# A change to a kernel

A Trainium2 kernel in raw Bass. Each change is traced through the code before it is run; then its result is given, and at the end why.

## The inputs

From the reference program:

~~~python
D_MODEL = 1024
BATCH = 1
SEQ = 256
DEPTH = 2
N_A_LAYERS = DEPTH // 2
N_B_LAYERS = DEPTH - N_A_LAYERS
EPS = 1e-6
PLE_DIM = 256
D_FF = ((8 * D_MODEL // 3 + 255) // 256) * 256
A_KEY_DIM = 128
A_HEADS = D_MODEL // A_KEY_DIM
A_VAL_DIM = D_MODEL // A_HEADS
A_WIDTH = A_HEADS * A_KEY_DIM
A_CHUNK = 64
B_HEADS = 16
B_NOPE = 128
B_ROPE = 64
B_VDIM = 128
B_Q_LORA = 512
B_KV_LORA = 256
Q_BLOCK = 128
ROPE_THETA = 10000.0
CHUNK = 64
NORM_EPS = 1e-6
SB_HEADS = 8
SB_HEAD_DIM = 64
SB_WIDTH = SB_HEADS * SB_HEAD_DIM
POOL_WINDOWS = (2, 4, 8, 16)
POOL_GROUPS = len(POOL_WINDOWS)
POOL_WIDTH = D_MODEL - SB_WIDTH
POOL_GROUP_DIM = POOL_WIDTH // POOL_GROUPS
EVEN_IN_WIDTH = 3 * SB_WIDTH + POOL_WIDTH
EVEN_MIX_WIDTH = SB_WIDTH + POOL_WIDTH
GLA_HEADS = 4
GLA_KEY_WIDTH = D_MODEL // 2
GLA_VALUE_WIDTH = D_MODEL
GLA_KEY_DIM = GLA_KEY_WIDTH // GLA_HEADS
GLA_VALUE_DIM = GLA_VALUE_WIDTH // GLA_HEADS
GLA_GATE_RANK = 16
GLA_TAU = 16.0
FFN_HIDDEN = 2816
CONV_WIDTH = 3
def setup_inputs(seed=0):
    out = dict(first_inputs(seed))
    for name, value in second_inputs(seed + 1).items():
        if name != "x":
            out[name + "_2"] = value
    return out
def setup_inputs(seed=0):
    import zlib
    import numpy as np
    out = dict(_drawn_inputs(seed))
    spreads = {}
    factors = {'a_out_gain': 3.8,
     'kv_norm_in': 8.0,
     'kv_latent_norm': 8.0,
     'b_q_norm': 8.0,
     'mix_norm_even_2': 3.008,
     'sb_q_gain_2': 8.0,
     'sb_k_gain_2': 8.0,
     'mix_norm_odd_2': 3.156,
     'gla_b_a_2': 8.0,
     'gla_o_gain_2': 6.632,
     'ffn_norm_2': 2.941,
     'ffn_conv_b_2': 5.959}
    for name, (base, spread) in spreads.items():
        noise = np.random.default_rng([zlib.crc32(name.encode()), seed]).standard_normal(out[name].shape)
        drawn = base * np.exp(spread * noise) if base else spread * noise
        out[name] = __import__('jax').numpy.asarray(drawn.astype(out[name].dtype))
    for name, factor in factors.items():
        out[name] = (out[name] * factor).astype(out[name].dtype)
    return out
~~~

## The kernel

This version passes the check below. Parts that the changes do not touch are left out, as marked.

~~~python
import numpy as np
from contextlib import ExitStack
import concourse.bass as bass
from concourse import mybir
F32 = mybir.dt.float32
F32R = mybir.dt.float32r
I32 = mybir.dt.int32
ALU = mybir.AluOpType
ACT = mybir.ActivationFunctionType
AX = mybir.AxisListType
P = 128
SEQ = 256
TB = SEQ // P
D = 1024
KD = D // P
# ... lines 16 to 23 left out
GLA_HEADS = 4
# ... lines 25 to 32 left out
LEVELS = 7
# ... lines 34 to 36 left out
        self.name, self.n, self.per, self.T, self.tiles = name, n, per, T, tiles
# ... lines 38 to 56 left out
    def mixer(name, n, proj, out, first, loop, last, opening=None):
# ... lines 58 to 79 left out
    for ph in phases:
# ... lines 81 to 138 left out
EXP_LN_SET = "natural_log_exp_and_others"
def build(nc, weights, xT, pT, positions, params, pool_w, w_a2, consts, level_mask, out, phases=PHASES):
# ... lines 141 to 143 left out
    norm_index = {}
    for ph in phases:
        if ph[1] in same_norm:
# ... lines 147 to 155 left out
    with ExitStack() as ctx:
        sems = {}
        def S(name):
            if name not in sems:
                sems[name] = ctx.enter_context(nc.semaphore(name))
            return sems[name]
        def sb(name, shape, dt=F32):
            return ctx.enter_context(nc.sbuf_tensor(name, shape, dt))
        def need(eng, name, value):
            if type(value) is int and value <= 0:
                return
            eng.wait_ge(S(name), value)
# ... lines 168 to 177 left out
        sumsq = sb("sumsq", [P, SEQ])
# ... lines 179 to 182 left out
        h_val = sb("h_val", [P, 2, SEQ])
        tmp = sb("tmp", [P, 8, SEQ])
# ... lines 185 to 203 left out
        wk = ctx.enter_context(nc.psum_tensor("wk", [P, 4, 512], F32))
# ... lines 205 to 216 left out
        def const(name, a=0, b=None):
            c0, n = CONSTS[name]
            return cst[:, c0 + a:c0 + (n if b is None else b)]
        def param(name, col=0, n=1):
            c0 = PARAMS[name][0]
            if type(col) is int:
                return par[:, c0 + col:c0 + col + n]
            return par[:, bass.ds(col + c0, n)]
        def over_tokens(ap, n):
            return ap.unsqueeze(1).to_broadcast([P, n, SEQ])
        block = ctx.enter_context(nc.Block())
        def stream_at(seg, i, k):
# ... lines 229 to 233 left out
            return b % SLOTS, i * (seg.per // SLOTS) + b // SLOTS
        def round_unit(act, seg, i, k):
            slot, turn = stream_at(seg, i, k)
            act.wait_ge(S(f"raw_landed{slot}"), turn * 16 + 16)
            need(act, "unit_used", seg.unit(i, k) - SLOTS + 1)
            n = seg.cols(k)
            nc.scalar.activation(w_hi[slot][:, 0:n], raw[slot][:, 0:n], ACT.Copy).then_inc(S("hi_ready"), 1)
        def round_next(act, seg, i, k):
            if type(i) is int:
                u = seg.unit(i, k) + SLOTS
                if u < n_units:
                    round_unit(act, *order[u])
            elif k + SLOTS < seg.per:
# ... lines 247 to 253 stand in the diff
            v.wait_ge(S("hi_ready"), seg.unit(i, k) + 1)
            nc.vector.tensor_tensor(w_lo[slot][:, 0:n], raw[slot][:, 0:n], w_hi[slot][:, 0:n].bitcast(F32),
                                    ALU.subtract).then_inc(S(f"lo_ready{slot}"), 1)
        def unit_done(eng, seg, i, k):
            eng.wait_ge(S("unit_used"), seg.unit(i, k) + 1)
        def use_tiles(pe, seg, i, first, handlers, signal=None, at_tile=None, wide=1):
            n_real = len(seg.tiles(0))
            for n, handler in enumerate(handlers):
                k, at = divmod(first + n * wide, seg.T)
                slot, turn = stream_at(seg, i, k)
                if at == 0:
                    pe.wait_ge(S(f"lo_ready{slot}"), turn + 1)
                assert at + wide <= seg.T
                cols = slice(at * P, (at + wide) * P)
# ... lines 268 to 292 left out
        def last_outputs(pe, seg, n_k):
            hs = out_tiles(n_k)
            for b in range(4):
                at = (n_k - 1) * KD + 2 * b
# ... lines 297 to 336 left out
        def before_of(name):
            at = [ph[1] for ph in phases].index(name)
            before = phases[at - 1] if at else (None, None)
            return phases[at - 2] if before[0] == "final" else before
        def x_begun(name):
            return KD - 2 if before_of(name)[0] == "ple" else 0
        def act_norm(act, name):
            nn = norm_index[name]
            if nn == 0:
                act.wait_ge(S("params_landed"), 16)
            kind = phases[[ph[1] for ph in phases].index(name)][0]
            before = before_of(name)
            outputs = before[0] in ("ffn", "conv", "hgrn", "mla", "even", "odd")
            own = [s for s in segs.values() if s.name.split(".")[0] == before[1]]
            if kind == "ple":
                round_next(act, own[-1], 0, 0)
            for k in range(x_begun(name), KD):
# ... lines 354 to 359 stand in the diff
                if same_norm[other] == name:
                    for k in range(KD):
                        act_x(act, other, k)
                        if k == 3:
                            round_next(act, segs[name], 0, 0)
            soon = kind not in ("ffn", "conv", "ple")
            if outputs and soon:
                round_next(act, own[-1], 0, 0)
# ... lines 368 to 370 left out
            if outputs and kind in ("ffn", "conv"):
                round_next(act, own[-1], 0, 0)
# ... lines 373 to 380 left out
        def norm_bank(name):
            return acc[:, 3, :] if name.startswith("ple") or name in same_norm.values() else wk[:, 3, :]
        def act_rstd_behind_final(act, name):
            nf, nn = norm_index["final"], norm_index[name]
            act.wait_ge(S("mean"), nn + 1)
# ... lines 386 to 400 left out
            nc.vector.tensor_tensor(rstd_tok[:, :], fin_r1[:, SEQ:ROWS], fin_r2[:, SEQ:ROWS], ALU.mult).then_inc(S("rstd_ready"), 2)
        def dve_final(v):
            for k in range(KD):
# ... lines 404 to 409 stand in the diff
        def act_squares(act, name):
            nn = norm_index[name]
            if name == "final":
                nc.scalar.activation(fin_squares, x[:, :, :], ACT.Square).then_inc(S("squares"), 1)
            elif behind_final(name):
                need(act, "sumsq", nn - 1)
                for k in range(KD):
                    last = nc.scalar.activation(tmp[:, k, :], x[:, k, :], ACT.Square, scale=param("final_norm", k))
                last.then_inc(S("squares"), 1)
            else:
                need(act, "sumsq", nn)
                nc.scalar.activation(tmp[:, :, :], x[:, :, :], ACT.Square).then_inc(S("squares"), 1)
        def act_rstd(act, name):
# ... lines 423 to 425 left out
            act.wait_ge(S("mean"), nn + 1)
            act.wait_ge(S("eps_ready"), 1)
            bank = norm_bank(name)
            nc.scalar.activation(ln_ms[:, :], bank[:, 0:SEQ], ACT.Ln, bias=eps[:, :]).then_inc(S("ln_mean"), 1)
            nc.scalar.activation(ln_tok[:, :], bank[:, SEQ:SEQ + 2 * TB], ACT.Ln, bias=eps[:, :]).then_inc(S("ln_mean"), 1)
# ... lines 431 to 433 left out
        def dve_rstd(v, name):
            if behind_final(name):
                dve_rstd_behind_final(v, name)
            v.wait_ge(S("rstd_ready"), 2 * norm_index[name] + 2)
        def dve_norm(v, name, update=None):
            nn = norm_index[name]
            if nn == 0:
                v.wait_ge(S("x_landed"), 16)
# ... lines 442 to 447 stand in the diff
                        update(0)
                    if k < KD - 2:
                        update(k // 2 + 1)
# ... lines 451 to 453 left out
                    for k in range(KD):
                        dve_x(v, other, k)
            if behind_final(name):
# ... lines 457 to 462 stand in the diff
                squares = fin_squares
            else:
                squares = tmp[:, :, :]
# ... lines 466 to 471 stand in the diff
            total, bank = norm_sum(name)
            if nn == 0:
                pe.wait_ge(S("consts_landed"), 16)
            pe.wait_ge(S("sumsq"), nn + 1)
            nc.tensor.matmul(bank[:, 0:SEQ], const("mean1024"), total, start=True, stop=True, skip_group_check=True)
            for b in range(TB):
                last = nc.tensor.matmul(bank[:, SEQ + 2 * b:SEQ + 2 * b + 2], total[:, b * P:b * P + P], const("mean1024", 0, 2),
                                        start=False, stop=True, skip_group_check=True)
            last.then_inc(S("mean"), 1)
# ... lines 481 to 484 left out
        for ph in phases:
# ... lines 486 to 492 left out
            if ph[0] != "final":
                own = [s for s in segs.values() if s.name.split(".")[0] == name]
# ... lines 495 to 499 left out
        def pe_ffn(pe, name):
            first, loop, last = ffn_segs(name)
            n0 = ffn_index[name] * NJ
            xs_hi, xs_lo = x_of(name)
            def up(seg, i, j, opening=False):
                for half in range(2):
                    need(pe, "up_read", 2 * (n0 + j) - 1 + half)
                    hs = []
                    for k in range(KD):
                        for n in range(2):
                            bank = wk[:, half + 2 if opening and name in same_norm else half, :]
                            hs.append(channel_tile(bank[:, n * SEQ:n * SEQ + SEQ], xs_hi[:, k, :], xs_lo[:, k, :],
                                                   start=(k == 0 and n == 0)))
                    if opening and name in same_norm:
# ... lines 514 to 518 left out
                        else:
# ... lines 520 to 522 left out
                            pe.wait_ge(S("rstd_ready"), 2 * norm_index[name] + 2)
# ... lines 524 to 550 left out
        def act_ffn(act, name, conv):
            first, loop, last = ffn_segs(name)
            n0 = ffn_index[name] * NJ
            c0 = conv_index[name] * NJ if conv else 0
            def group(j):
                if conv:
                    for half in range(2):
# ... lines 558 to 560 left out
                        for n in range(2):
                            tile = j * 2 + (22 * half + n)
                            col = (tile + 44 * conv_index[name]) * 4
                            nc.scalar.activation(cv[half][:, n, :], src[:, n, 2:258], ACT.Identity, scale=param("conv", col + 2),
                                                 bias=param("conv", col + 3)).then_inc(S("conv_last"), 1)
                    act.wait_ge(S("conv_two"), 4 * (c0 + j) + 2)
                    need(act, "h_ready", n0 + j)
                    nc.scalar.activation(ff_act, cv[4], ACT.Silu).then_inc(S("silu"), 1)
                else:
                    act.wait_ge(S("up_read"), 2 * (n0 + j) + 1)
                    need(act, "h_ready", n0 + j)
                    nc.scalar.activation(ff_act, ff_gate[:, :, 0:SEQ], ACT.Silu).then_inc(S("silu"), 1)
            def hidden(j, used, half_used=0):
# ... lines 574 to 578 left out
                nc.scalar.activation(h_hi[:, 0, :], h_val[:, 0, :], ACT.Copy).then_inc(S("h_hi_ready"), 1)
                need(act, "unit_used", used)
                nc.scalar.activation(h_hi[:, 1, :], h_val[:, 1, :], ACT.Copy).then_inc(S("h_hi_ready"), 1)
# ... lines 582 to 602 left out
        def dve_ffn(v, name, conv):
            first, loop, last = ffn_segs(name)
# ... lines 605 to 607 left out
            def group(seg, i, j, ahead=()):
                bank = banks[2:4] if seg is first and name in same_norm else banks[0:2]
# ... lines 610 to 613 left out
                else:
                    need(v, "silu", n0 + j)
                o = 2 if conv else 0
                nc.vector.tensor_tensor(ff_gate[:, :, o:o + SEQ], bank[0], over_tokens(rstd[:, :], 2), ALU.mult).then_inc(S("up_read"), 1)
                if 0 in ahead:
                    dve_rest(v, loop, j, 0)
                unit_done(v, seg, i, 31 // seg.T)
                if conv:
                    need(v, "conv_last", 4 * (c0 + j))
                    need(v, "conv_two", 4 * (c0 + j))
                need(v, "h_ready", n0 + j)
                nc.vector.tensor_tensor(ff_up[:, :, o:o + SEQ], bank[1], over_tokens(rstd[:, :], 2), ALU.mult).then_inc(S("up_read"), 1)
                if not conv:
                    for k in (1, 2):
# ... lines 628 to 633 stand in the diff
                            col = (j * 2 + (22 * half + n) + 44 * conv_index[name]) * 4
                            v.wait_ge(S("conv_last"), 4 * (c0 + j) + 2 * half + n + 1)
                            v.wait_ge(S("up_read"), 2 * (n0 + j) + 1 + half)
                            need(v, "conv_two", 4 * (c0 + j) - 4 + 2 * half + n + 1)
                            nc.vector.scalar_tensor_tensor(cv[2 + half][:, n, :], src[:, n, 1:257], param("conv", col + 1),
                                                           cv[half][:, n, :], ALU.mult, ALU.add).then_inc(S("conv_one"), 1)
                        if half == 0:
                            need(v, "silu", n0 + j)
                        else:
                            need(v, "h_ready", n0 + j)
                        for n in range(2):
                            col = (j * 2 + (22 * half + n) + 44 * conv_index[name]) * 4
                            v.wait_ge(S("conv_one"), 4 * (c0 + j) + 2 * half + n + 1)
# ... lines 647 to 653 stand in the diff
                    v.wait_ge(S("up_read"), 2 * (n0 + j) + 2)
                v.wait_ge(S("silu"), n0 + j + 1)
                need(v, "h_hi_ready", 2 * (n0 + j))
                need(v, "h_lo_ready", 2 * (n0 + j))
                nc.vector.tensor_tensor(h_val[:, :, :], ff_act, cv[5] if conv else ff_up[:, :, 0:SEQ], ALU.mult).then_inc(S("h_ready"), 1)
                for k in range(2):
                    v.wait_ge(S("h_hi_ready"), 2 * (n0 + j) + (k + 1))
                    nc.vector.tensor_tensor(h_lo[:, k, :], h_val[:, k, :], h_hi[:, k, :].bitcast(F32), ALU.subtract).then_inc(S("h_lo_ready"), 1)
                if 2 in ahead[-1:]:
                    dve_rest(v, loop, j, 2)
            if name not in same_norm:
                dve_rest(v, loop, 0, 0)
            v.wait_ge(S("rstd_ready"), 2 * norm_index[name] + 2)
            if conv:
# ... lines 668 to 677 left out
        class Steps:
            def __init__(self, sem, *names):
                self.sem, self.names = sem, names
            def done(self, ins, name):
                assert name in self.names
                ins.then_inc(S(self.sem), 1)
            def after(self, eng, i, name):
                need(eng, self.sem, i * len(self.names) + (self.names.index(name) + 1))
        def scan(out_, decay, add, first=0.0):
# ... lines 687 to 689 left out
        def take(*shape_of):
            at, out_ = 0, []
# ... lines 692 to 696 left out
        def tiles(ap, n):
            return ap.rearrange("p (n t) -> p n t", n=n)
        def mixer_segs(name):
            return [segs[f"{name}.{s}"] for s in ("proj0", "proj1", "loop", "out0", "out1")]
        def out_used(name, i):
            _, _, loop, out0, _ = mixer_segs(name)
# ... lines 703 to 708 left out
        def proj_place(name, i):
            proj0, proj1, loop, _, _ = mixer_segs(name)
            if type(i) is int and i < 2:
                return (proj0, proj1)[i], 0
            return loop, i - 2
# ... lines 714 to 744 left out
        def pe_hgrn(pe):
            proj0, _, loop, out0, out1 = mixer_segs("hgrn")
            kt, qt = tiles(hg_kt, 8), tiles(hg_qt, 8)
            def round_(i, rnd):
                for slot, level in enumerate(HG_ROUNDS[rnd]):
                    b, n = divmod(slot, 2)
                    for blk in range(TB):
                        tok = slice(blk * P, blk * P + P)
                        keys, queries = (kt[:, level, tok], qt[:, level, tok]) if level < LEVELS else (hg_k[:, tok], hg_q[:, tok])
                        c = (2 * n + blk) * P
                        last = nc.tensor.matmul(wk[:, 2 + b, c:c + P], keys, queries, start=(n == 0 and blk == 0), stop=True,
                                                skip_group_check=True)
                HG_P_SCORES.done(last, ("round_a", "round_b")[rnd])
            def mean(i):
                HG_A_SQUARE.after(pe, i, "square")
                HG_P_MEAN.done(nc.tensor.matmul(wk[:, 3, 0:SEQ], const("mean128"), hg_sq, start=True, stop=True,
                                                skip_group_check=True), "mean")
            f_q = side_by_side(x_tiles(wk[:, 0, 0:SEQ], True), x_tiles(wk[:, 0, SEQ:512], False))
            def body(i, has_next=True, has_last=True):
# ... lines 764 to 788 left out
                HG_P_SCORES.done(nc.tensor.matmul(wk[:, 0, 0:P], kt[:, LEVELS, 0:P], qt[:, LEVELS, P:SEQ], start=True, stop=True,
                                                  skip_group_check=True), "across")
# ... lines 791 to 801 left out
                HG_P_O.done(nc.tensor.matmul(wk[:, 2, P:SEQ], hg_v[:, P:SEQ], hg_st[:, SEQ:384], start=False, stop=True,
                                             skip_group_check=True), "o")
# ... lines 804 to 816 left out
        def act_hgrn(act):
            proj0, proj1, loop, out0, out1 = mixer_segs("hgrn")
            def rms(i):
                HG_P_MEAN.after(act, i, "mean")
                HG_A_OUT.done(nc.scalar.activation(hg_ln, wk[:, 3, 0:SEQ], ACT.Ln, bias=eps[:, :]), "ln")
                HG_A_OUT.after(act, i, "ln")
                HG_A_OUT.done(nc.scalar.activation(hg_rms, hg_ln, ACT.Exp, scale=-0.5), "rms")
# ... lines 824 to 838 left out
            def square(i):
                HG_P_O.after(act, i, "o")
                HG_A_SQUARE.done(nc.scalar.activation(hg_sq, wk[:, 2, 0:SEQ], ACT.Square), "square")
            def hi(i):
                HG_V_OUT.after(act, i, "y")
                need(act, "unit_used", out_used("hgrn", i))
                HG_A_OUT.done(nc.scalar.activation(h_hi[:, 0, :], h_val[:, 0, :], ACT.Copy), "hi")
# ... lines 846 to 886 left out
        def dve_hgrn(v):
# ... lines 888 to 891 left out
            def f(i):
                if type(i) is int and i == 0:
                    v.wait_ge(S("mean"), norm_index["hgrn"] + 1)
# ... lines 895 to 944 left out
            def normed(i):
                HG_A_OUT.after(v, i, "rms")
                HG_V_OUT.done(mul(hg_n, wk[:, 2, 0:SEQ], hg_rms), "normed")
            def y(i):
                HG_V_OUT.after(v, i, "normed")
                HG_A_OUT_GATE.after(v, i, "sigmoid")
                HG_V_OUT.done(nc.vector.scalar_tensor_tensor(h_val[:, 0, :], hg_n, param("a_out_gain"), hg_sg, ALU.mult, ALU.mult), "y")
            def lo(i):
                HG_A_OUT.after(v, i, "hi")
                HG_V_OUT.done(nc.vector.tensor_tensor(h_lo[:, 0, :], h_val[:, 0, :], h_hi[:, 0, :].bitcast(F32), ALU.subtract), "lo")
# ... lines 955 to 1019 left out
        def pe_ple(pe, name):
# ... lines 1021 to 1033 left out
            pe.wait_ge(S("rstd_ready"), 2 * norm_index[name] + 2)
# ... lines 1035 to 1059 left out
        def dve_ple(v, name):
            gate, p0 = segs[name + ".gate"], ple_index[name]
            v.wait_ge(S("rstd_ready"), 2 * norm_index[name] + 2)
# ... lines 1063 to 1078 left out
        _, la_sq, la_ln, la_rms, la_n, kr_in, kr_a, kr_b = take(1600, 1024, 256, 256, 1024, 256, 256, 256)
        def latent_of(name):
            return (2, "mean256", "kv_latent_norm", c_hi, c_lo) if name == "kv" else (4, "mean512", "b_q_norm", q_hi, q_lo)
        def pe_latent(pe, name):
# ... lines 1083 to 1092 left out
            pe.wait_ge(S("rstd_ready"), 2 * norm_index[name] + 1)
            pe_mla_keys(pe, 0, 0)
            pe_latent_mean(pe, name)
        def pe_latent_mean(pe, name):
# ... lines 1097 to 1103 left out
            if name == "kv":
                pe.wait_ge(S("kr_scaled"), 1)
                nc.tensor.matmul(wk[:, 1, SEQ:512], const("rotate"), kr_in, start=True, stop=True, skip_group_check=True).then_inc(S("kr_rotated"), 1)
# ... lines 1107 to 1134 left out
        def dve_latent(v, name):
# ... lines 1136 to 1140 left out
            v.wait_ge(S("rstd_ready"), 2 * norm_index[name] + 2)
            unit_done(v, seg, 0, seg.per - 1)
            LA_V.done(nc.vector.tensor_tensor(lat[:, 0:2, :], tiles(wk[:, 0, :], 2), over_tokens(rstd[:, :], 2), ALU.mult), "first")
            if name == "kv":
# ... lines 1145 to 1151 left out
                nc.vector.tensor_tensor(k_rope[:, :], kr_a, kr_b, ALU.add).then_inc(S("kr_turned"), 1)
# ... lines 1153 to 1189 left out
        ml_qn, ml_qr0, ml_qa, ml_qb, _, ml_kn, ml_vt, ml_v, ml_s, ml_e, ml_p, ml_pt, ml_stat, ml_qr = take(
            512, 256, 256, 256, 256, 512, 512, 512, 768, 768, 768, 768, 16, 512)
# ... lines 1192 to 1297 left out
            def hi(i):
                ML_V_OUT.after(act, i, "o")
                need(act, "unit_used", out_used("mla", i))
                ML_A_OUT.done(nc.scalar.activation(h_hi[:, :, :], h_val[:, :, :], ACT.Copy), "hi")
# ... lines 1302 to 1364 left out
            def lo(i):
                ML_V_OUT.after(v, i, "o")
                ML_A_OUT.after(v, i, "hi")
                ML_V_OUT.done(nc.vector.tensor_tensor(h_lo[:, :, :], h_val[:, :, :], h_hi[:, :, :].bitcast(F32), ALU.subtract), "lo")
# ... lines 1369 to 1418 left out
        def pe_even(pe):
# ... lines 1420 to 1425 left out
            def z(i):
                EV_V_NORMED.after(pe, i, "k")
                EV_V_OUT.after(pe, i - 1, "o")
                for h in range(2):
                    r = slice(64 * h, 64 * h + 64)
                    nc.tensor.matmul(wk[:, 2 + h, 0:SEQ], ev_k[r, 0:P], ev_q[r, :], start=True, stop=True, skip_group_check=True)
                    last = nc.tensor.matmul(wk[:, 2 + h, SEQ:384], ev_k[r, P:SEQ], ev_q[r, P:SEQ], start=False, stop=True, skip_group_check=True)
                EV_P_Z.done(last, "z")
# ... lines 1434 to 1441 left out
            def o(i):
# ... lines 1443 to 1455 left out
                EV_P_O.done(nc.tensor.matmul(wk[:, 0, P:SEQ], ev_xb[:, P:SEQ], band[:, SEQ:384], start=False, stop=True,
                                             skip_group_check=True), "pooled")
# ... lines 1458 to 1496 left out
        def act_even(act):
            proj0, proj1, loop, out0, out1 = mixer_segs("even")
            def square(i):
                EV_V_QK.after(act, i, "qk")
                EV_P_MEAN.after(act, i - 1, "mean")
                EV_A_SQUARE.done(nc.scalar.activation(ev_sq, ev_qk, ACT.Square), "square")
            def rms(i):
                EV_P_MEAN.after(act, i, "mean")
                EV_A_RMS.done(nc.scalar.activation(ev_ln, wk[:, 0, :], ACT.Ln, bias=eps[:, :]), "ln")
                EV_A_RMS.after(act, i, "ln")
                EV_V_NORMED.after(act, i - 1, "k")
                EV_A_RMS.done(nc.scalar.activation(ev_rms, ev_ln, ACT.Exp, scale=-0.5), "rms")
# ... lines 1509 to 1520 left out
            def hi(i):
                EV_V_OUT.after(act, i, "pool")
                need(act, "unit_used", out_used("even", i))
                EV_A_OUT.done(nc.scalar.activation(h_hi[:, :, :], h_val[:, :, :], ACT.Copy), "hi")
# ... lines 1525 to 1530 left out
            for i in range(SB_PAIRS):
                seg, at = proj_place("even", i + 1)
# ... lines 1533 to 1547 left out
        def dve_even(v):
            dve_rstd(v, "even")
            nc.vector.tensor_scalar(sb_gain, param("sb_q_gain_2"), 0.125, None, ALU.mult).then_inc(S("even_gain"), 1)
# ... lines 1551 to 1554 left out
            def normed(i):
                EV_A_RMS.after(v, i, "rms")
                EV_P_Z.after(v, i - 1, "z")
                EV_V_NORMED.done(nc.vector.scalar_tensor_tensor(ev_q, ev_qk[:, 0:SEQ], sb_gain, ev_rms[:, 0:SEQ], ALU.mult, ALU.mult), "q")
                EV_V_NORMED.done(nc.vector.scalar_tensor_tensor(ev_k, ev_qk[:, SEQ:512], param("sb_k_gain_2"), ev_rms[:, SEQ:512],
                                                                ALU.mult, ALU.mult), "k")
            def values(i):
                unit_done(v, *proj_place("even", i), 1)
                EV_P_O.after(v, i - 1, "pooled")
                for name, buf, c in (("v", ev_v, 0), ("xb", ev_xb, P)):
                    for b in range(TB):
                        last = nc.vector.tensor_scalar(buf[:, b * P:b * P + P], wk[:, 1, c + b * SEQ:c + b * SEQ + P],
                                                       rstd_tok[:, 2 * b:2 * b + 1], None, ALU.mult)
                    EV_V_VALUES.done(last, name)
# ... lines 1569 to 1594 left out
            def lo(i):
                EV_A_OUT.after(v, i, "hi")
                EV_V_OUT.done(nc.vector.tensor_tensor(h_lo[:, :, :], h_val[:, :, :], h_hi[:, :, :].bitcast(F32), ALU.subtract), "lo")
# ... lines 1598 to 1620 left out
        od_k, od_q, od_low, od_z, od_a, od_e, od_g, od_b, od_ex, od_kt, od_s, od_v, od_r, od_sr, od_sq, od_ln, od_rms, od_n = take(
            256, 256, 256, 256, 256, 256, 256, 256, 640, 1024, 384, 512, 512, 512, 512, 256, 256, 512)
        od_be = small[:, 16:20]
        ones_row = const("ones_row")
        CH = 64
        OD_P_LOGIT = Steps("odd_logit", "mean", "logit")
# ... lines 1627 to 1629 left out
        OD_A_SILU = Steps("odd_silu", "silu")
        OD_A_SQUARE = Steps("odd_square", "square")
        OD_A_OUT = Steps("odd_act_out", "ln", "rms", "hi")
        OD_V_KQ = Steps("odd_kq", "k", "q")
        OD_V_R = Steps("odd_r", "r")
# ... lines 1635 to 1641 stand in the diff
            r_tiles = x_tiles(wk[:, 1, 0:SEQ], True) + x_tiles(wk[:, 1, SEQ:512], False)
            v_tiles = x_tiles(lambda b: wk[:, 2, b * SEQ:b * SEQ + SEQ], True, tokens=True)
            def mean_logit(i):
                if i == 0:
                    pe.wait_ge(S("odd_low_ready"), 1)
                    pe.wait_ge(S("w_a2_landed"), 16)
                if i < GLA_HEADS:
                    OD_V_KQ.after(pe, i, "q")
                if i:
                    OD_A_SQUARE.after(pe, i - 1, "square")
                    for n in range(2):
                        last = nc.tensor.matmul(wk[:, 0, 0:SEQ], const("mean256"), od_sq[:, n * SEQ:n * SEQ + SEQ], start=(n == 0), stop=(n == 1),
                                                skip_group_check=True)
                    OD_P_LOGIT.done(last, "mean")
                if i < GLA_HEADS:
                    last = nc.tensor.matmul(wk[:, 0, SEQ:512], w_a2_sb[:, i * P:i * P + P], od_low[0:16, :], start=not i, stop=True,
                                            skip_group_check=True)
# ... lines 1659 to 1665 stand in the diff
                    last = nc.tensor.matmul(wk[:, 3, c * CH:c * CH + CH], kt[:, c, 0:P], q, start=(c == 0), stop=True, skip_group_check=True)
                for c in (2, 3):
                    last = nc.tensor.matmul(wk[:, 3, SEQ + (c - 2) * CH:SEQ + (c - 1) * CH], kt[:, c, P:SEQ], od_q[:, c * CH:c * CH + CH],
                                            start=False, stop=True, skip_group_check=True)
                OD_P_S.done(last, "s")
            def o(i):
                OD_V_S.after(pe, i, "s")
                OD_V_V.after(pe, i, "v")
                for n in range(2):
                    nc.tensor.matmul(wk[:, 3, n * SEQ:n * SEQ + SEQ], od_v[:, n * P:n * P + P], od_s[:, 0:SEQ], start=(n == 0), stop=False,
                                     skip_group_check=True)
                    last = nc.tensor.matmul(wk[:, 3, n * SEQ + P:n * SEQ + SEQ], od_v[:, SEQ + n * P:SEQ + n * P + P], od_s[:, SEQ:384],
                                            start=False, stop=True, skip_group_check=True)
                OD_P_O.done(last, "o")
            low_tiles = x_tiles(wk[:, 2, 0:SEQ], True)
            for k in range(KD):
                x_lo_ready(pe, "odd", k)
# ... lines 1683 to 1691 stand in the diff
                seg = proj_place("odd", i + 1)
                s(i)
                if has_next:
# ... lines 1695 to 1697 left out
                if has_next:
                    OD_V_R.after(pe, i, "r")
                    use_tiles(pe, *seg, 16, r_tiles)
                    mean_logit(i + 1)
                    OD_V_V.after(pe, i, "v")
                    use_tiles(pe, *seg, 32, v_tiles, wide=2)
                if i and has_next:
                    OD_V_OUT.after(pe, i - 1, "lo")
# ... lines 1706 to 1713 left out
        def act_odd(act):
            proj0, proj1, loop, out0, out1 = mixer_segs("odd")
            def decay(i):
                OD_V_KEYS.after(act, i, "z")
                OD_A_DECAY.done(nc.scalar.activation(od_a, od_z, ACT.Abs), "abs")
                OD_A_DECAY.after(act, i, "abs")
                OD_A_DECAY.done(nc.scalar.activation(od_e, od_a, ACT.Exp, scale=-1.0), "exp")
                OD_A_DECAY.after(act, i, "exp")
                OD_A_DECAY.done(nc.scalar.activation(od_a, od_e, ACT.Ln, bias=1.0), "ln")
            def key_decays(i):
                OD_V_KEYS.after(act, i, "ends")
                at = 0
                for c in range(4):
                    n = (c + 1) * CH
                    last = nc.scalar.activation(od_ex[:, at:at + n], od_b[:, 0:n], ACT.Exp, scale=-1.0 / 16, bias=od_be[:, c:c + 1])
                    at += n
# ... lines 1730 to 1736 stand in the diff
                OD_P_O.after(act, i, "o")
                OD_P_LOGIT.after(act, i, "mean")
                OD_A_SQUARE.done(nc.scalar.activation(od_sq, wk[:, 3, :], ACT.Square), "square")
            def rms(i):
# ... lines 1741 to 1788 stand in the diff
            def kq(i):
                seg, at = proj_place("odd", i)
                unit_done(v, seg, at, 15 // seg.T)
                OD_P_S.after(v, i - 1, "s")
                OD_V_KQ.done(mul(od_k, wk[:, 0, 0:SEQ], rstd[:, :]), "k")
                OD_V_KQ.done(nc.vector.scalar_tensor_tensor(od_q, wk[:, 0, SEQ:512], A_SCALE, rstd[:, :], ALU.mult, ALU.mult), "q")
            def r(i):
                seg, at = proj_place("odd", i)
                unit_done(v, seg, at, 31 // seg.T)
                OD_A_SILU.after(v, i - 1, "silu")
                OD_V_R.done(nc.vector.tensor_tensor(tiles(od_r, 2), tiles(wk[:, 1, :], 2), over_tokens(rstd[:, :], 2), ALU.mult), "r")
            def z(i):
                OD_P_LOGIT.after(v, i, "logit")
                OD_A_OUT.after(v, i - 1, "ln")
                OD_V_KEYS.done(nc.vector.tensor_scalar(od_z, wk[:, 0, SEQ:512], param("gla_b_a_2", i), None, ALU.add), "z")
            def running_sum(i):
                OD_A_DECAY.after(v, i, "ln")
                OD_V_KEYS.after(v, i, "z")
                OD_V_KEYS.done(nc.vector.scalar_tensor_tensor(od_g, od_z, 0.0, od_a, ALU.min, ALU.subtract), "g")
                OD_V_KEYS.after(v, i, "g")
                OD_V_KEYS.done(scan(od_b, ones_row, od_g), "b")
                OD_V_KEYS.after(v, i, "b")
                OD_V_KEYS.done(nc.vector.tensor_scalar(od_be, od_b[:, CH - 1:SEQ:CH], 1.0 / 16, None, ALU.mult), "ends")
            def keys(i):
                OD_A_DECAY.after(v, i, "decays")
                OD_V_KQ.after(v, i, "k")
                at = 0
                for c in range(4):
                    n = (c + 1) * CH
                    last = mul(tiles(od_kt, 4)[:, c, 0:n], od_k[:, 0:n], od_ex[:, at:at + n])
                    at += n
                OD_V_KEYS.done(last, "kt")
            def values(i):
                seg, at = proj_place("odd", i)
                unit_done(v, seg, at, 47 // seg.T)
                OD_P_O.after(v, i - 1, "o")
                for b in range(TB):
                    last = nc.vector.tensor_scalar(od_v[:, b * SEQ:b * SEQ + SEQ], wk[:, 2, b * SEQ:b * SEQ + SEQ],
                                                   rstd_tok[:, 2 * b:2 * b + 1], None, ALU.mult)
                OD_V_V.done(last, "v")
            def s(i):
# ... lines 1830 to 1872 stand in the diff
        MIXERS = {"hgrn": (pe_hgrn, act_hgrn, dve_hgrn), "mla": (pe_mla, act_mla, dve_mla),
                  "even": (pe_even, act_even, dve_even), "odd": (pe_odd, act_odd, dve_odd)}
        @block.sync
        def _(sp):
            tables_behind = segs[angles_in + ".loop"] if angles_in else next(iter(segs.values()))
            for s in segs.values():
                w = weights[s.name]
                if s.name.endswith(".in"):
                    need(sp, f"lo_ready{(s.base - 1) % SLOTS}", (s.base - 1) // SLOTS)
                    sp.dma_start(p_in, pT[ple_index[s.name[:-3]]]).then_inc(S("p_landed"), 16)
                def load(i, k, row, turn):
                    slot = stream_at(s, i, k)[0]
                    need(sp, f"lo_ready{slot}", turn)
# ... lines 1886 to 1913 left out
        def _(g):
            nc.gpsimd.memset(zero[:, :].bitcast(F32), 0.0).then_inc(S("zero_ready"), 1)
            nc.gpsimd.memset(eps[:, :], EPS).then_inc(S("eps_ready"), 1)
            for s in segs.values():
                if s.name in rests_on_dve:
                    continue
                def rest(i, k):
                    slot = stream_at(s, i, k)[0]
                    g.wait_ge(S("hi_ready"), s.unit(i, k) + 1)
                    n = s.cols(k)
                    for a in range(0, n, REST_COLS):
                        b = min(a + REST_COLS, n)
                        last = nc.gpsimd.tensor_tensor(w_lo[slot][:, a:b], raw[slot][:, a:b],
                                                       w_hi[slot][:, a:b].bitcast(F32), ALU.subtract)
# ... lines 1928 to 1934 stand in the diff
                            rest(i, k)
        @block.scalar
        def _(act):
            round_unit(act, *order[0])
            if angles_in is None:
                act_angles(act)
            for ph in phases:
                kind, name = ph[0], ph[1]
                if kind in ("ffn", "conv"):
                    act_ffn(act, name, kind == "conv")
                elif kind == "ple":
                    act_ple(act, name)
                elif kind == "final":
# ... lines 1948 to 1953 left out
        def _(pe):
# ... lines 1955 to 1969 left out
        def _(v):
# ... lines 1971 to 1998 left out
def declare_and_build(nc, shapes, phases=PHASES):
# ... lines 2000 to 2032 left out
    before = (j < s) * 1.0
# ... lines 2034 to 2056 left out
        for half in range(2):
# ... lines 2058 to 2062 left out
def _inputs(a, phases=PHASES):
# ... lines 2064 to 2071 left out
    conv = np.concatenate([a["ffn_conv_w_2"], a["ffn_conv_b_2"][:, None, :]], axis=1)
    conv = conv.reshape(2, 4, 44, P).transpose(3, 0, 2, 1).reshape(P, 2 * 44 * 4)
# ... lines 2074 to 2092 left out
~~~

## The check

Each version is built for the chip and then run in the instruction-level simulator with its race detector on. The run must end, and the outputs must be finite and agree with the reference within bounds. A version can fail by a data race, a semaphore race, a deadlock, NaN or inf, wrong values, a read of memory that it has not written, or a refusal by the build. The simulator fills memory that was never written with NaN and refuses most reads of bytes that still belong to an earlier tile. The race detector takes semaphore waits and drains, with what follows from them, as order. Queue order serves between TensorE's matmuls and transposes, except in the row-tile case below; on another engine it does not order a compute instruction's write after an earlier compute instruction's read, whatever the distance. It also counts as data races, when nothing orders them, two engines on one PSUM bank and 32-partition quadrant, reads included; two matmuls from different row tiles of one tiling mode into one bank and quadrant; and two Pool instructions in which different Q7 cores both read or both write the same 16 partitions, the cores being counted from each operand's start partition. A wait on an engine's compute instruction covers its earlier compute instructions. Most reads of SBUF or PSUM bytes last written under another tensor's name are refused, padding included.

## Change 1, to the kernel above

~~~diff
--- before.py
+++ after.py
@@ -247,7 +247,9 @@
                 round_unit(act, seg, i, k + SLOTS)
             else:
                 round_unit(act, seg, i + 1, k + SLOTS - seg.per)
-        rests_on_dve = [ph[1] + ".loop" for ph in phases if ph[0] in ("ffn", "conv")]
+        rests_on_dve = [ph[1] + ".loop" for ph in phases if ph[0] in ("ffn", "conv", "odd")]
+        rests_on_dve += ["odd.proj1", "odd.out0", "odd.out1"]
+        rests_on_dve_too = [("odd.proj0", 1), ("odd.proj0", 2)]
         def dve_rest(v, seg, i, k):
             slot = stream_at(seg, i, k)[0]
             n = seg.cols(k)
@@ -354,6 +356,10 @@
                 act_x(act, name, k)
                 if nn == 0 and k % 4 == 3:
                     round_unit(act, *order[(k + 1) // 4])
+            if name in in_halves:
+                act_squares_in_halves(act, name)
+                round_next(act, own[-1], 0, 0)
+                return nc.scalar.preload_act_table_set(EXP_LN_SET)
             if name in ("even", "odd"):
                 nc.scalar.preload_act_table_set(EXP_LN_SET)
             for other in same_norm:
@@ -404,6 +410,29 @@
                 nc.vector.scalar_tensor_tensor(x[:, k, :], x_chunk("final", k), param("final_norm", k), fin_r1[:, 0:SEQ],
                                                ALU.mult, ALU.mult).then_inc(S("x_normed"), 1)
             v.wait_ge(S("x_normed"), KD)
+        sumsq_2 = h_val[:, 0, :]
+        in_halves = {name: n for n, name in enumerate(ph[1] for ph in phases if ph[0] == "odd")}
+        def act_squares_in_halves(act, name):
+            need(act, "sumsq", norm_index[name])
+            for half in range(2):
+                c = slice(4 * half, 4 * half + 4)
+                nc.scalar.activation(tmp[:, c, :], x[:, c, :], ACT.Square).then_inc(S(("half_squares", "squares")[half]), 1)
+        def dve_sum_of_halves(v, name):
+            need(v, "mean", norm_index[name])
+            for half, total in enumerate((sumsq[:, :], sumsq_2)):
+                v.wait_ge(*((S("squares"), norm_index[name] + 1) if half else (S("half_squares"), in_halves[name] + 1)))
+                part = tmp[:, 4 * half:4 * half + 4, :].rearrange("p k t -> p t k")
+                last = nc.vector.tensor_reduce(total, part, AX.X, ALU.add)
+            last.then_inc(S("sumsq"), 1)
+        def pe_mean_of_halves(pe, name):
+            bank = norm_bank(name)
+            pe.wait_ge(S("sumsq"), norm_index[name] + 1)
+            for half, total in enumerate((sumsq[:, :], sumsq_2)):
+                nc.tensor.matmul(bank[:, 0:SEQ], const("mean1024"), total, start=not half, stop=half == 1, skip_group_check=True)
+                for b in range(TB):
+                    last = nc.tensor.matmul(bank[:, SEQ + 2 * b:SEQ + 2 * b + 2], total[:, b * P:b * P + P], const("mean1024", 0, 2),
+                                            start=False, stop=half == 1, skip_group_check=True)
+            last.then_inc(S("mean"), 1)
         def act_free_xhi(act, name):
             u = x_free[name]
             need(act, "unit_used", u)
@@ -442,6 +471,8 @@
                 v.wait_ge(S("params_landed"), 16)
             if name in ple_index:
                 dve_ple_p(v, name)
+            if name == "odd":
+                nc.vector.memset(od_kt, 0.0)
             for k in range(x_begun(name), KD):
                 if update and k % 2 == 0:
                     if k == 0:
@@ -457,6 +488,8 @@
                 dve_sumsq(v, "final")
             dve_sumsq(v, name)
         def dve_sumsq(v, name):
+            if name in in_halves:
+                return dve_sum_of_halves(v, name)
             nn = norm_index[name]
             v.wait_ge(S("squares"), nn + 1)
             if name == "final":
@@ -466,6 +499,8 @@
                 need(v, "mean", nn - 1 if behind_final(name) else nn)
             nc.vector.tensor_reduce(norm_sum(name)[0], squares.rearrange("p k t -> p t k"), AX.X, ALU.add).then_inc(S("sumsq"), 1)
         def pe_mean(pe, name):
+            if name in in_halves:
+                return pe_mean_of_halves(pe, name)
             if behind_final(name):
                 pe_mean(pe, "final")
             nn = norm_index[name]
@@ -628,6 +663,8 @@
                         if k in ahead[:-1]:
                             dve_rest(v, loop, j, k)
                 if conv:
+                    if seg is first:
+                        dve_rest(v, loop, j, 1)
                     for half in range(2):
                         src = (ff_gate, ff_up)[half]
                         for n in range(2):
@@ -647,7 +684,7 @@
                             nc.vector.scalar_tensor_tensor(cv[4 + half][:, n, :], src[:, n, 0:256], param("conv", col),
                                                            cv[2 + half][:, n, :], ALU.mult, ALU.add).then_inc(S("conv_two"), 1)
                     for k in (1, 2):
-                        if k in ahead[:-1]:
+                        if k in ahead[:-1] and (k > 1 or seg is not first):
                             dve_rest(v, loop, j, k)
                     v.wait_ge(S("conv_two"), 4 * (c0 + j) + 4)
                 else:
@@ -1635,7 +1672,7 @@
         OD_V_KEYS = Steps("odd_keys", "z", "g", "b", "ends", "kt")
         OD_V_V = Steps("odd_v", "v")
         OD_V_S = Steps("odd_s", "s")
-        OD_V_OUT = Steps("odd_out", "normed", "y", "lo")
+        OD_V_OUT = Steps("odd_out", "gated", "y", "lo")
         def pe_odd(pe):
             proj0, _, loop, out0, out1 = mixer_segs("odd")
             kq_tiles = side_by_side(x_tiles(wk[:, 0, 0:SEQ], True), x_tiles(wk[:, 0, SEQ:512], False))
@@ -1659,7 +1696,7 @@
                     last.then_inc(S("odd_logit"), 1 if i else 2)
             def s(i):
                 OD_V_KEYS.after(pe, i, "kt")
-                OD_V_OUT.after(pe, i - 1, "normed")
+                OD_V_OUT.after(pe, i - 1, "gated")
                 kt = tiles(od_kt, 4)
                 for c in range(4):
                     q = od_q[:, c * CH:c * CH + CH]
@@ -1683,9 +1720,10 @@
                 use_tiles(pe, segs["odd.low"], 0, k, low_tiles[k:k + 1])
                 use_tiles(pe, proj0, 0, 2 * k, kq_tiles[2 * k:2 * k + 2])
             pe_mean(pe, "odd")
-            use_tiles(pe, proj0, 0, 16, r_tiles)
+            use_tiles(pe, proj0, 0, 16, r_tiles[:6])
+            mean_logit(0)
+            use_tiles(pe, proj0, 0, 22, r_tiles[6:])
             pe_clear_acc(pe, "odd")
-            mean_logit(0)
             use_tiles(pe, proj0, 0, 32, v_tiles, wide=2)
             for i in range(GLA_HEADS):
                 has_next = i + 1 < GLA_HEADS
@@ -1730,7 +1768,7 @@
                 OD_A_DECAY.done(last, "decays")
             def silu(i):
                 OD_V_R.after(act, i, "r")
-                OD_V_OUT.after(act, i - 1, "y")
+                OD_V_OUT.after(act, i - 1, "gated")
                 OD_A_SILU.done(nc.scalar.activation(od_sr, od_r, ACT.Silu), "silu")
                 nc.scalar.preload_act_table_set(EXP_LN_SET)
             def square(i):
@@ -1741,48 +1779,54 @@
                 OD_P_LOGIT.after(act, i + 1, "logit" if i + 1 < GLA_HEADS else "mean")
                 OD_A_OUT.done(nc.scalar.activation(od_ln, wk[:, 0, 0:SEQ], ACT.Ln, bias=eps[:, :]), "ln")
                 OD_A_OUT.after(act, i, "ln")
-                OD_V_OUT.after(act, i - 1, "normed")
+                OD_V_OUT.after(act, i - 1, "y")
                 OD_A_OUT.done(nc.scalar.activation(od_rms, od_ln, ACT.Exp, scale=-0.5), "rms")
             def hi(i):
                 OD_V_OUT.after(act, i, "y")
                 need(act, "unit_used", out_used("odd", i))
                 OD_A_OUT.done(nc.scalar.activation(h_hi[:, :, :], h_val[:, :, :], ACT.Copy), "hi")
             act_norm(act, "odd")
+            act_rstd(act, "odd")
             round_next(act, segs["odd.low"], 0, 0)
+            decay(0)
             round_next(act, proj0, 0, 0)
-            act_rstd(act, "odd")
-            round_next(act, proj0, 0, 1)
-            decay(0)
             key_decays(0)
             silu(0)
+            round_next(act, proj0, 0, 1)
             round_next(act, proj0, 0, 2)
-            for i in range(GLA_HEADS):
-                has_next = i + 1 < GLA_HEADS
-                seg, at = proj_place("odd", i + 1)
-                rounds = iter(range(seg.per)) if has_next else iter(())
-                def round_units(n):
-                    for _, k in zip(range(n), rounds):
-                        round_next(act, seg, at, k)
-                if i:
-                    hi(i - 1)
-                round_units(1 if seg.per > 3 else 0)
+            square(0)
+            round_next(act, proj1, 0, 0)
+            rms(0)
+            decay(1)
+            round_next(act, proj1, 0, 1)
+            key_decays(1)
+            round_next(act, proj1, 0, 2)
+            silu(1)
+            for i in range(1, GLA_HEADS - 1):
+                closing = i == GLA_HEADS - 2
+                hi(i - 1)
+                round_next(act, loop, i - 1, 0)
                 square(i)
-                round_units(1)
-                if has_next:
-                    rms(i)
-                    decay(i + 1)
-                    round_units(1)
-                    key_decays(i + 1)
-                    round_units(1)
-                    silu(i + 1)
-                    round_units(seg.per)
-                elif i:
-                    round_next(act, out0, 0, 0)
+                round_next(act, loop, i - 1, 1)
+                rms(i)
+                decay(i + 1)
+                round_next(act, loop, i - 1, 2)
+                key_decays(i + 1)
+                round_next(act, loop, i - 1, 3)
+                silu(i + 1)
+                round_next(act, loop, i - 1, 4)
+                if not closing:
+                    round_next(act, loop, i - 1, 5)
+            hi(GLA_HEADS - 2)
+            square(GLA_HEADS - 1)
             rms(GLA_HEADS - 1)
+            round_next(act, loop, loop.n - 1, 5)
             hi(GLA_HEADS - 1)
+            round_next(act, out0, 0, 0)
         def dve_odd(v):
+            proj0, proj1, loop, out0, out1 = mixer_segs("odd")
+            dve_rest(v, proj0, 0, 1)
             dve_rstd(v, "odd")
-            nc.vector.memset(od_kt, 0.0)
             unit_done(v, segs["odd.low"], 0, 0)
             mul(od_low, wk[:, 2, 0:SEQ], rstd[:, :]).then_inc(S("odd_low_ready"), 1)
             v.wait_ge(S("odd_low_ready"), 1)
@@ -1830,43 +1874,71 @@
                 OD_P_S.after(v, i, "s")
                 OD_P_O.after(v, i - 1, "o")
                 OD_V_S.done(nc.vector.tensor_copy(od_s, wk[:, 3, 0:384]), "s")
-            def normed(i):
+            def gated(i):
+                OD_A_SQUARE.after(v, i, "square")
+                OD_A_SILU.after(v, i, "silu")
+                OD_V_OUT.after(v, i - 1, "y")
+                for n in range(2):
+                    last = nc.vector.scalar_tensor_tensor(od_n[:, n * SEQ:n * SEQ + SEQ], wk[:, 3, n * SEQ:n * SEQ + SEQ],
+                                                          param("gla_o_gain_2", n), od_sr[:, n * SEQ:n * SEQ + SEQ], ALU.mult, ALU.mult)
+                OD_V_OUT.done(last, "gated")
+            def y(i):
+                OD_V_OUT.after(v, i, "gated")
                 OD_A_OUT.after(v, i, "rms")
-                OD_V_OUT.after(v, i - 1, "y")
-                OD_V_OUT.done(nc.vector.tensor_tensor(tiles(od_n, 2), tiles(wk[:, 3, :], 2), over_tokens(od_rms, 2), ALU.mult), "normed")
-            def y(i):
-                OD_V_OUT.after(v, i, "normed")
-                OD_A_SILU.after(v, i, "silu")
                 OD_A_OUT.after(v, i - 1, "hi")
                 OD_V_OUT.after(v, i - 1, "lo")
-                for n in range(2):
-                    last = nc.vector.scalar_tensor_tensor(h_val[:, n, :], od_n[:, n * SEQ:n * SEQ + SEQ], param("gla_o_gain_2", n),
-                                                          od_sr[:, n * SEQ:n * SEQ + SEQ], ALU.mult, ALU.mult)
-                OD_V_OUT.done(last, "y")
+                OD_V_OUT.done(nc.vector.tensor_tensor(h_val[:, :, :], tiles(od_n, 2), over_tokens(od_rms, 2), ALU.mult), "y")
             def lo(i):
                 OD_A_OUT.after(v, i, "hi")
                 OD_V_OUT.done(nc.vector.tensor_tensor(h_lo[:, :, :], h_val[:, :, :], h_hi[:, :, :].bitcast(F32), ALU.subtract), "lo")
             kq(0)
             z(0)
+            dve_rest(v, proj0, 0, 2)
             running_sum(0)
+            dve_rest(v, proj1, 0, 0)
             keys(0)
             r(0)
             values(0)
-            for i in range(GLA_HEADS):
-                has_next = i + 1 < GLA_HEADS
+            dve_rest(v, proj1, 0, 1)
+            s(0)
+            dve_rest(v, proj1, 0, 2)
+            kq(1)
+            dve_rest(v, loop, 0, 0)
+            r(1)
+            gated(0)
+            z(1)
+            running_sum(1)
+            y(0)
+            keys(1)
+            dve_rest(v, loop, 0, 1)
+            values(1)
+            dve_rest(v, loop, 0, 2)
+            for i in range(1, GLA_HEADS - 1):
+                closing = i == GLA_HEADS - 2
                 s(i)
-                if i:
-                    lo(i - 1)
-                if has_next:
-                    kq(i + 1)
-                    r(i + 1)
-                    z(i + 1)
-                    normed(i)
-                    running_sum(i + 1)
-                    y(i)
-                    keys(i + 1)
-                    values(i + 1)
-            normed(GLA_HEADS - 1)
+                lo(i - 1)
+                if i > 1:
+                    dve_rest(v, loop, i - 1, 2)
+                kq(i + 1)
+                dve_rest(v, loop, i - 1, 3)
+                r(i + 1)
+                gated(i)
+                z(i + 1)
+                running_sum(i + 1)
+                y(i)
+                keys(i + 1)
+                dve_rest(v, loop, i - 1, 4)
+                values(i + 1)
+                dve_rest(v, loop, i - 1, 5)
+                if closing:
+                    dve_rest(v, out0, 0, 0)
+                else:
+                    dve_rest(v, loop, i, 0)
+                    dve_rest(v, loop, i, 1)
+            s(GLA_HEADS - 1)
+            lo(GLA_HEADS - 2)
+            dve_rest(v, out1, 0, 0)
+            gated(GLA_HEADS - 1)
             y(GLA_HEADS - 1)
             lo(GLA_HEADS - 1)
             return dve_add_acc(v, "odd", 1.0, mixer_segs("odd")[4])
@@ -1928,7 +2000,8 @@
                     last.then_inc(S(f"lo_ready{slot}"), 1)
                 if s.n == 1:
                     for k in range(s.per):
-                        rest(0, k)
+                        if (s.name, k) not in rests_on_dve_too:
+                            rest(0, k)
                 else:
                     with g.Fori(0, s.n) as i:
                         for k in range(s.per):
~~~

### Trace

1. The diff, in order.
   - `rests_on_dve` gains `odd.loop`, `odd.proj1`, `odd.out0` and `odd.out1`. `rests_on_dve_too` names units 1 and 2 of `odd.proj0`.
   - `act_norm` gets an early path for odd. New functions square `x` into `tmp` in two halves (`half_squares`, `squares`), reduce them into `sumsq` and `h_val[:, 0, :]`, and accumulate both in the norm bank wk[3].
   - `memset(od_kt)` moves into `dve_norm`. `dve_sumsq` and `pe_mean` dispatch to the new functions.
   - In conv, `dve_rest(loop, j, 1)` moves ahead of the taps when `seg is first`.
   - `OD_V_OUT` "normed" becomes "gated". `mean_logit(0)` moves inside the r tiles.
   - The odd ACT and DVE schedules are unrolled, with rests on VectorE. Pool skips the two listed units.

2. Half sums. `act_squares_in_halves` first needs `sumsq` ≥ nn, so the last reader of `tmp` has finished. Half 0 raises `half_squares` to 1 (`in_halves["odd"]` is 0), and half 1 raises `squares` to nn+1, the count the passing version gives. VectorE waits for each. `sumsq` is overwritten only after `mean` ≥ nn.
   Can `h_val[:, 0, :]` still be in use? ACT's earlier `h_hi` copies were waited for through `h_hi_ready`. VectorE's own `h_lo` reads are followed by PE output work and by x updates that depend on it. A later write is `y(0)`, behind rms(0), behind logit(1), which PE issues after both mean matmuls. That closes reuse on both sides.

3. Mean matmuls. Half 0 writes columns 0:256 with start=True, which clears the bits of bank 3. The narrow columns 256:260 then find clear bits and overwrite. Half 1 has start=False everywhere and adds. The Trainium skill's PSUM page says a matmul without `first_mm` adds where the bit is set and overwrites where it is clear, so both sums are complete. Operands are F32 SBUF tensors, as the single sum was.

4. `od_kt` memset. In `take`, it spans columns 2688:3712 of shared scratch. Does it hit conv data still being read? The last conv product reads `ff_act` and `cv[5]`, raises `h_ready`, and ACT's `h_hi` depends on that; VectorE waits `h_hi_ready` before finishing. Silu and tap reads precede it through their semaphores. keys(0) writes after VectorE waits on its own `odd_low_ready`, which covers the memset. The scratch definition and the x updates are left out; no printed later access in the norm touches this range.

5. Unit numbers. From the calls, SLOTS is 3. Number low 0, proj0 1–3, proj1 4–6, loop 7–18, out0 19, out1 20. The printed rounds give per = 6 and two loop trips. ACT rounds unit u+3 after u is used. New ACT order: 2 in `act_norm`, then 3, 4, 5, 6, 7, 8, 9, then 10–15 for i=1, 16–20 for i=2, then 21 and 22. None is skipped or swapped.
   VectorE order is 2, 3, 4, 5, 6, 7, 8, 9; then 10, 11, 12, 13, 14; then 15, 16, 17, 18, 19; then 20. Pool takes 0, 1, 21 and 22. Each unit has one remainder.

6. Can Pool and VectorE increments of one `lo_ready` race? Unit 4 is rounded only after unit 1 is used, and PE used unit 1 after its `lo_ready` wait. The same holds for 18 and 21. Increments of one slot are ordered, and SP reloads on the same counts.

7. Opening trip. VectorE writes remainder 2, needing `hi_ready` 3 from `act_norm`. kq(0) needs unit 1 used. PE runs six r tiles from unit 2, then `mean_logit(0)`, which waits for `odd_low_ready` and "q"; neither needs the remaining r tiles. Logit clears bank 0 only after kq(0) read it, while r accumulates in bank 1. The second call starts at tile 22, offset 6, so it needs no new unit wait.
   z(0), remainder 3, decay(0), running_sum(0), remainder 4 (unit 1 used), keys(0), r(0), values(0), remainder 5 and s(0) follow. Remainder 6 needs unit 3 used, which values(0) already observed. Remainder 7 follows square(0), whose o(0) has its operands. The trip ends with r(1), gated(0), z(1), y(0).

8. Middle trip i=1. With a loop T of 12, inferred from 64 tiles in six units, kq(2) needs units 7 and 8 used; their remainders exist. r(2) needs unit 9 used, through v tile 35; its remainder exists, and values(1) has released bank 2. Remainder 10 needs only unit 7 used. Values(2) needs unit 10. Remainders 11 and 12 follow rounds needing 8 and 9. Remainder 14 needs 11 used: PE's output tiles have remainder 11 and lo(0). No cycle.

9. Last trips. At i=2, remainder 15 precedes kq(3), and 16 precedes r(3) and values(3). Remainder 19 needs 16 used. Unit 20 needs 17 used, which needs lo(1) and remainder 17, both earlier. hi(2) can need 18 used; 18 is written before s(3). Remainder 20 is written before gated(3). hi(3) follows round 21, which needs 18; it needs no remainder 21. The hidden PE lines between s(i) and r are unseen.

10. Gate order. Multiplication by silu and gain now precedes rms: the same product. gated(i) waits for square(i) and silu(i), so ACT has left bank 3. PE s(i+1) waits for gated(i). `od_n` is protected by y(i-1), `od_sr` by gated in `silu`, `od_rms` by y(i-1), and `h_val` by hi and lo. The one bank-3 tensor operand per instruction is legal.

11. Conv hunk. The new early remainder is loop unit 1; the later one is skipped for `first`, so it is written once if the hidden call's `ahead` holds 1. Could ACT round it only after its Silu, which needs `conv_two`? The ACT call order (lines 582 to 602) is left out. The round of loop unit 1 needs only the up tiles of first unit 0 finished, so nothing printed forces a cycle.

12. Weighing: no printed step gives a failure. The riskiest new access is the write to `h_val[:, 0, :]`, closed by the output dependency before and the logit/rms chain after. Residual doubt lies in the hidden conv rounding order and scratch layout. Forecast: the version should pass.

Verdict before the run: it passes the check (chance of passing: 77 in 100).

### Result

The version passed the check.

## Why change 1 passed

A near version deadlocked:

~~~text
DeadlockException: Deadlock detected!
simulate(): machine quiescent with 44 timeline(s) still parked — deadlock:
  core 0 I-10181: parked on SemWait { wait: SyncWait { sync_type: semaphore, id: 121, ant_name: Some("squares"), wait_mode: sem_ge_imm, wait_value: Some(13), wait_reg: None }, receive_overhead_ns: 11 }
  core 0 I-10512: parked on SemWait { wait: SyncWait { sync_type: semaphore, id: 109, ant_name: Some("lo_ready2"), wait_mode: sem_ge_reg, wait_value: None, wait_reg: Some("SP_tmp_533") }, receive_overhead_ns: 0 }
[cut]
~~~

From that version to this one:

~~~diff
--- before.py
+++ after.py
@@ -417,9 +417,9 @@
             for half in range(2):
                 c = slice(4 * half, 4 * half + 4)
-                nc.scalar.activation(tmp[:, c, :], x[:, c, :], ACT.Square).then_inc(S("half_squares"), 1)
+                nc.scalar.activation(tmp[:, c, :], x[:, c, :], ACT.Square).then_inc(S(("half_squares", "squares")[half]), 1)
         def dve_sum_of_halves(v, name):
             need(v, "mean", norm_index[name])
             for half, total in enumerate((sumsq[:, :], sumsq_2)):
-                v.wait_ge(S("half_squares"), 2 * in_halves[name] + half + 1)
+                v.wait_ge(*((S("squares"), norm_index[name] + 1) if half else (S("half_squares"), in_halves[name] + 1)))
                 part = tmp[:, 4 * half:4 * half + 4, :].rearrange("p k t -> p t k")
                 last = nc.vector.tensor_reduce(total, part, AX.X, ALU.add)
~~~

The easiest place to break is the shared `squares` count. It is one running count for all norms: `dve_sumsq` waits `v.wait_ge(S("squares"), nn + 1)`, so each norm must add exactly one. The odd norm leaves the usual path through `if name in in_halves`, and its own squares must still make that addition. `.then_inc(S(("half_squares", "squares")[half]), 1)` does it: half 0 raises `half_squares` to 1, and half 1 raises `squares` to nn+1. VectorE waits on those same two values before each reduction.

In the near version both halves raised `half_squares`. Its local waits, 1 and 2, were met, so the odd norm itself worked, but `squares` stayed one short from then on. A later norm's wait for 13, nn = 12, could see only 12. The message prints that parked wait: `squares`, value 13. That it is the norm directly after odd is likely, since the phase list is left out. The parked `lo_ready2` wait is likely downstream: the stopped engines no longer release weight slots. The deciding rule comes from the code's counting.

The new total in `h_val[:, 0, :]` also holds: `y(0)`, its next writer, waits for rms(0), which waits for logit(1), queued on PE after both mean matmuls.

The trace in hindsight. Step 2 decided it: it gave half 1's increment as `squares` to nn+1, the same count as before, which is exactly what the near version lacked. It did not say that later norms depend on that addition. One sentence is false: step 7 says that the opening trip ends with y(0), but keys(1), remainder 8, values(1) and remainder 9 follow it in the diff. The verdict does not rest on it.

The recount agrees: remainders 2 to 20 once each on VectorE, rounds 2 to 22 in order on ACT, and `od_kt` at 2688 to 3712 of the `take` sizes. SLOTS = 3, the loop's T of 12, the scratch layout in step 4 and the conv rounding order in step 11 rested on left-out lines or inference. The pass settles the doubts about conv rounding and scratch for the simulator's check; nothing was run on a chip.

To carry over. When one user of a shared running semaphore is moved to its own path, check that the new path still adds the same amount to that semaphore, because the absolute waits of later users count it.
